# A change to a kernel

A Trainium2 kernel in Tile. Each change is traced through the code before it is run; then its result is given, and at the end why.

## The inputs

From the reference program:

~~~python
D_MODEL = 1024
BATCH = 1
SEQ = 2048
DEPTH = 1
DEC_BATCH = 8
DEC_SEQ = 16
PAST_LEN = 512
CHUNK = 64
Q_BLOCK = 128
EPS = 1e-6
D_SSD = 512
SSD_HEAD_DIM = 64
N_SSD_HEADS = D_SSD // SSD_HEAD_DIM
N_SSD_GROUPS = 2
SSD_HEADS_PER_GROUP = N_SSD_HEADS // N_SSD_GROUPS
D_STATE = 128
SSD_CONV_W = 4
SSD_CONV_DIM = D_SSD + 2 * N_SSD_GROUPS * D_STATE
D_FOX = 512
FOX_HEAD_DIM = 64
N_FOX_HEADS = D_FOX // FOX_HEAD_DIM
FOX_SCALE = FOX_HEAD_DIM ** -0.5
D_MIX = D_SSD + D_FOX
IN_COLS = D_SSD + SSD_CONV_DIM + N_SSD_HEADS + 3 * D_FOX + N_FOX_HEADS
D_FF = 2816
FFN_CONV_W = 3
kernel_name = 'hymba_ssd_fox_convffn_stream_step'
_drawn_inputs = setup_inputs
def setup_inputs(seed: int = 0) -> dict:
    key = jax.random.key(seed)
    ks = jax.random.split(key, 24)
    f32 = jnp.float32
    nrm = lambda k, shape, s=1.0: jax.random.normal(k, shape, f32) * s
    dt0 = jnp.exp(jax.random.uniform(ks[12], (DEPTH, N_SSD_HEADS), f32) * (math.log(0.1) - math.log(0.001)) + math.log(0.001))
    return {
        'x_prompt': nrm(ks[0], (BATCH, SEQ, D_MODEL)),
        'x_sample': nrm(ks[1], (DEC_BATCH, DEC_SEQ, D_MODEL)),
        'cache_fox_k': nrm(ks[2], (DEPTH, DEC_BATCH, PAST_LEN, N_FOX_HEADS, FOX_HEAD_DIM)),
        'cache_fox_v': nrm(ks[3], (DEPTH, DEC_BATCH, PAST_LEN, N_FOX_HEADS, FOX_HEAD_DIM)),
        'cache_fox_logf': jax.nn.log_sigmoid(nrm(ks[4], (DEPTH, DEC_BATCH, PAST_LEN, N_FOX_HEADS)) + 3.0),
        'state_ssd': nrm(ks[5], (DEPTH, DEC_BATCH, N_SSD_HEADS, SSD_HEAD_DIM, D_STATE), 0.5),
        'state_ssd_conv': nrm(ks[6], (DEPTH, DEC_BATCH, SSD_CONV_W - 1, SSD_CONV_DIM)),
        'state_ffn_conv': nrm(ks[7], (DEPTH, DEC_BATCH, FFN_CONV_W - 1, 2 * D_FF)),
        'norm1_g': 1.0 + nrm(ks[8], (DEPTH, D_MODEL), 0.02),
        'w_in': nrm(ks[9], (DEPTH, D_MODEL, IN_COLS), D_MODEL ** -0.5),
        'ssd_conv_w': nrm(ks[10], (DEPTH, SSD_CONV_W, SSD_CONV_DIM), SSD_CONV_W ** -0.5),
        'ssd_conv_b': nrm(ks[11], (DEPTH, SSD_CONV_DIM), 0.02),
        'ssd_dt_bias': dt0 + jnp.log(-jnp.expm1(-dt0)),
        'ssd_a_log': jnp.log(jax.random.uniform(ks[13], (DEPTH, N_SSD_HEADS), f32, 1.0, 16.0)),
        'ssd_d': 1.0 + nrm(ks[14], (DEPTH, N_SSD_HEADS), 0.1),
        'ssd_norm_g': 1.0 + nrm(ks[15], (DEPTH, D_SSD), 0.02),
        'fox_f_bias': jax.random.uniform(ks[16], (DEPTH, N_FOX_HEADS), f32, 1.0, 5.0),
        'w_out': nrm(ks[17], (DEPTH, D_MIX, D_MODEL), D_MIX ** -0.5),
        'norm2_g': 1.0 + nrm(ks[18], (DEPTH, D_MODEL), 0.02),
        'w_up': nrm(ks[19], (DEPTH, D_MODEL, 2 * D_FF), D_MODEL ** -0.5),
        'ffn_conv_w': nrm(ks[20], (DEPTH, FFN_CONV_W, 2 * D_FF), FFN_CONV_W ** -0.5),
        'ffn_conv_b': nrm(ks[21], (DEPTH, 2 * D_FF), 0.02),
        'w_down': nrm(ks[22], (DEPTH, D_FF, D_MODEL), D_FF ** -0.5),
        'final_norm_g': 1.0 + nrm(ks[23], (D_MODEL,), 0.02),
    }
def setup_inputs(seed=0):
    import zlib
    import numpy as np
    out = dict(_drawn_inputs(seed))
    spreads = {}
    factors = {'cache_fox_logf': 8.203,
     'ssd_norm_g': 3.718,
     'norm2_g': 2.874,
     'ffn_conv_b': 4.457,
     'final_norm_g': 8.437}
    for name, (base, spread) in spreads.items():
        noise = np.random.default_rng([zlib.crc32(name.encode()), seed]).standard_normal(out[name].shape)
        drawn = base * np.exp(spread * noise) if base else spread * noise
        out[name] = __import__('jax').numpy.asarray(drawn.astype(out[name].dtype))
    for name, factor in factors.items():
        out[name] = (out[name] * factor).astype(out[name].dtype)
    return out
~~~

## The kernel

This version passes the check below. Parts that the changes do not touch are left out, as marked.

~~~python
from contextlib import ExitStack
import concourse.bass as bass
import concourse.tile as tile
from concourse import mybir
from concourse.masks import make_identity
from concourse._compat import with_exitstack
F32 = mybir.dt.float32
F32R = mybir.dt.float32r
BF16 = mybir.dt.bfloat16
AF = mybir.ActivationFunctionType
ALU = mybir.AluOpType
AX = mybir.AxisListType
PSUM = bass.MemoryType.PSUM
DRAM = bass.MemoryType.DRAM
P = 128
D = 1024
KT = D // P
SEQ = 2048
NB = 8
# ... lines 20 to 22 left out
NTILE = TOK // P
SMP = NTILE - 1
# ... lines 25 to 27 left out
NFF = FF // P
# ... lines 29 to 31 left out
PAD1 = 4
PAD2 = 2
NPART = 4
# ... lines 35 to 40 left out
KB = 4
DQ = "sass"
YB = 9
WB = 6
XB = 1
QB = 4
PB = 5
WA = 3
# ... lines 49 to 54 left out
def hybrid_step(ctx: ExitStack, tc: tile.TileContext, i: dict, o: dict):
    nc = tc.nc
    V, S, G, T = nc.vector, nc.scalar, nc.gpsimd, nc.tensor
    dma, dW, dS, dA = ({"s": nc.sync, "a": nc.scalar, "g": nc.gpsimd}[x].dma_start for x in DQ)
    ctx.enter_context(nc.allow_non_contiguous_dma(reason="small layout moves"))
    dram = ctx.enter_context(tc.tile_pool(name="dram", bufs=1, space=DRAM))
# ... lines 61 to 67 left out
    mix_d = dram.tile([NTILE, P, KT, P], F32, name="mix_d")
# ... lines 69 to 72 left out
    const = ctx.enter_context(tc.tile_pool(name="const", bufs=1))
    ident = const.tile([P, P], F32, name="ident")
# ... lines 75 to 78 left out
    cb = B.enter_context(tc.tile_pool(name="cb", bufs=1, side="right"))
    ones = cb.tile([P, P], F32, name="ones")
    V.memset(ones, 1.0)
    g1c = cb.tile([P, KT], F32, name="g1c")
    nc.scalar.dma_start(g1c, i["g1c"])
    def split(src, hi, lo, heng, leng):
        if heng is S:
            S.copy(hi, src)
        else:
            heng.tensor_copy(hi, src)
        leng.tensor_sub(lo, src, hi.bitcast(F32))
    def split2(src, hi, lo, leng):
        S.copy(hi, src)
        m = src.shape[1] // 2
        for c in (slice(0, m), slice(m, 2 * m)):
            leng.tensor_sub(lo[:, c], src[:, c], hi[:, c].bitcast(F32))
    def rsq(ss, n):
        G.tensor_scalar(ss, ss, 1.0 / n, EPS, op0=ALU.mult, op1=ALU.add)
        G.tensor_tensor(ss, ss, mhalf[:, 0:ss.shape[1]], op=ALU.pow)
# ... lines 98 to 108 left out
    psb = B.enter_context(tc.tile_pool(name="psb", bufs=1, space=PSUM, side="right"))
    ap_ = A.enter_context(tc.tile_pool(name="a", bufs=1, reuse_waits="tile"))
    psa = A.enter_context(tc.tile_pool(name="psa", bufs=1, space=PSUM, reuse_waits="tile"))
    def at(shape, tag, bufs, dt=F32):
        return ap_.tile(shape, dt, tag=tag, name=tag, bufs=bufs)
# ... lines 114 to 117 left out
    def bt_(shape, tag, bufs, dt=F32):
        return bp.tile(shape, dt, tag=tag, name=tag, bufs=bufs)
# ... lines 120 to 125 left out
    def a_head(p):
        first = p == 0
        prev = wins_of[p - 1][-1] if p else None
        wins_of[p] = []
        todo = []
        for e, w in enumerate(part_windows(p)):
            todo.append((e, w, w[0] // P, 2, PAD1, i["xTw"][w[0] // 256]))
            if w[2]:
                todo.append((e, w, SMP, 1, PAD1 + w[1] - w[0], i["xTs"]))
        def load(e, w, c0, n, col, xsrc):
            xTs = []
            for kk in range(0, KT, 4):
                xT = at([P, 4, 256], "qk" if first and e and n == 2 else "xT", 2)
                dma(xT[:, :, :n * P], xsrc[:, kk:kk + 4])
                xTs.append(xT)
            return xTs
        def sizes_by_columns(n, xTs):
            sq = at([P, 2, 4, 256], "cmw", WA)
            for kk in range(2):
                S.activation(sq[:, kk, :, :n * P], xTs[kk][:, :, :n * P], AF.Square)
            pz = tpt()
            for c in range(n):
                for k in range(KT):
                    T.matmul(pz[:, c:c + 1], sq[:, k // 4, k % 4, c * P:(c + 1) * P], ones[:, 0:1], start=k == 0, stop=k == KT - 1)
            ss = at([P, 2], "ss", 4)
# ... lines 151 to 170 stand in the diff
            N = n * P
            if col == PAD1:
                W = win_width(w, PAD1)
                wt = at([P, 2, KT, W], f"nT{e}", 1, F32R)
                if not e and first:
                    V.memset(wt[:, :, :, 0:PAD1].bitcast(F32), 0.0)
                else:
                    pw, pt = wins_of[p][0] if e else prev
                    ed = PAD1 + pw[1] - pw[0]
                    V.tensor_copy(wt[:, :, :, 0:PAD1], pt[:, :, :, ed - PAD1:ed].bitcast(F32))
                wins_of[p].append((w, wt))
            wt = wins_of[p][e][1]
            pr = tpt()
            for c in range(n):
                T.matmul(pr[:, c * P:(c + 1) * P], ones, dgs[c], start=True, stop=True)
            for kk in range(0, KT, 4):
                xT = xTs[kk // 4]
                for k in range(4):
# ... lines 189 to 209 stand in the diff
        xTs = load(*todo[1])
        dgs = diagonals(ss[2:4])
        yield
        yield from rows(*todo[1], xTs, dgs)
        yield
    def gates(p, dtf):
        n = 5 if p == 0 else 4
        cs = [SMP] if p == 0 else []
        t = at([P, 5, 16], "g_t", 1)
        u = at([P, 5, 16], "g_u", 1)
        s = at([P, 5, 16], "g_s", 1)
        z = at([P, 5, 16], "g_z", 1)
        ac = at([P, 5, 16], "g_a", 1)
        t, u, s, z, ac = (x[:, :n] for x in (t, u, s, z, ac))
        V.tensor_add(t, dtf[:, :n], b16[:, None, :].to_broadcast([P, n, 16]))
# ... lines 225 to 230 stand in the diff
        V.tensor_mul(z, s, s)
# ... lines 232 to 237 stand in the diff
        ld = at([P, 5, 16], "g_ld", 1)[:, :n]
        V.tensor_mul(ld[:, :, 0:8], t[:, :, 0:8], abc[:, None, :].to_broadcast([P, n, 8]))
        V.tensor_scalar_mul(ld[:, :, 8:16], t[:, :, 8:16], -1.0)
        lf = at([P, 5, 8], "g_lf", 1)[:, :n]
        V.tensor_copy(lf, ld[:, :, 8:16])
# ... lines 243 to 248 stand in the diff
        T.matmul(pc[:, 128:192], ones, ld[:, 0:4].rearrange("p c x -> p (c x)"), start=True, stop=True)
        if p == 0:
            T.matmul(pc[:, 64:80], btri, ld[:, 4], start=True, stop=True)
            T.matmul(pc[:, 192:208], blk2, ld[:, 4], start=True, stop=True)
        ct = at([P, 2, 5, 16], "g_ct", 1)[:, :, :n]
        V.tensor_copy(ct, pc[:, 0:256].rearrange("p (a c x) -> p a c x", a=2, x=16)[:, :, :n])
        tp_ = at([P, 5, 8], "g_tp", 1)[:, :n]
        V.tensor_sub(tp_, ct[:, 1, :, 0:8], ct[:, 0, :, 0:8])
        regs = [(slice(0, 4), slice(4 * p, 4 * p + 4))] + ([(slice(4, 5), slice(SMP, SMP + 1))] if p == 0 else [])
        for a, b in regs:
            V.tensor_copy(dt_t[:, b], t[:, a, 0:8])
            V.tensor_copy(acs[:, b], ct[:, 0, a, 0:8])
# ... lines 261 to 266 stand in the diff
        pr = tpt()
        T.transpose(pr[0:8 * n, 0:P], an[:, 0:8 * n], ident)
        ar = at([40, P], "g_ar", 1)
        V.tensor_copy(ar[0:8 * n], pr[0:8 * n, 0:P])
        dS(ac_d[4 * p:4 * p + 4].rearrange("c h p -> (c h) p"), ar[0:32])
        if p == 0:
            dS(ac_d[SMP], ar[32:40])
        nf = at([P, 4, 8], "g_nf", 1)
        for c in range(4):
            V.scalar_tensor_tensor(nf[:, c], ct[:, 0, c, 8:16], -1.0, car, op0=ALU.mult, op1=ALU.subtract)
            V.tensor_add(car, car, ct[:, 1, c, 8:16])
        nh = at([P, 2, 32], "g_nh", 1, F32R)
        split(nf.rearrange("p c h -> p (c h)"), nh[:, 0], nh[:, 1], V, V)
        yield
        for a in range(2):
            pr = tpt()
            for c in range(4):
                T.transpose(pr[0:8, c * P:(c + 1) * P], nh[:, a, c * 8:(c + 1) * 8].bitcast(F32), ident)
# ... lines 285 to 293 left out
        T.matmul(pd[:, 0:64], ones, dm.rearrange("p b h -> p (b h)"), start=True, stop=True)
        S.activation(decs.rearrange("p b h -> p (b h)"), pd[:, 0:64], AF.Exp)
        clf = at([P, 512], "xT", 2)
        dma(clf[:, 0:256], i["clf"])
        pc = tpt()
        T.matmul(pc[:, 0:256], tri, clf[:, 0:256], start=True, stop=True)
        T.matmul(pc[:, 256:512], ones, clf[:, 0:256], start=True, stop=True)
        lcs = pc[:, 0:256].rearrange("p (b c h) -> p b c h", c=4, h=8)
        ltt = pc[:, 256:512].rearrange("p (b c h) -> p b c h", c=4, h=8)
        snf = at([P, 512], "xt", XB)[:, 0:256].rearrange("p (b h c) -> p b h c", h=8, c=4)
# ... lines 304 to 309 left out
        split(snf.rearrange("p b h c -> p (b h c)"), snh[:, 0], snh[:, 1], V, V)
        yield
        pr = tpt()
        for a in range(4):
            T.transpose(pr[:, a * P:(a + 1) * P], snh[:, a // 2, (a % 2) * P:(a % 2 + 1) * P].bitcast(F32), ident)
# ... lines 315 to 321 left out
        V.tensor_reduce(ow, ow8, op=ALU.add, axis=AX.X)
        V.scalar_tensor_tensor(ow, ct[:, 0, 4, 8:16], -1.0, ow, op0=ALU.mult, op1=ALU.subtract)
        owh = at([P, 2, 8], "g_owh", 1, F32R)
        split(ow, owh[:, 0], owh[:, 1], V, V)
        yield
        pr = tpt()
# ... lines 328 to 343 stand in the diff
                    a = PAD1 + (c * P if c != SMP else w[1]) - w[0]
                    for k in range(KT):
                        we = wm[k // 4][:, :, k % 4]
                        T.matmul(ps[:, :n], wt[:, 0, k, a:a + P], we[:, 0, :n], start=k == 0, stop=False)
                        T.matmul(ps[:, :n], wt[:, 0, k, a:a + P], we[:, 1, :n], start=False, stop=False)
                        T.matmul(ps[:, :n], wt[:, 1, k, a:a + P], we[:, 0, :n], start=False, stop=k == KT - 1)
                        if k == KT // 2 - 1:
# ... lines 351 to 356 stand in the diff
                vt = at([P, 256], "ev", 3)
                S.copy(vt, ps[:, 0:256])
                dS(o["v"][c][:, half * 256:(half + 1) * 256], vt)
                if half == 1:
                    V.tensor_copy(dtf[:, 4 if c == SMP else c % 4], ps[:, 256:272])
            return f
        def use_z(half):
            def f(ps, c):
                th = at([P, 256], "ev", 3)
                S.activation(th, ps[:, 0:256], AF.Tanh, scale=0.5)
                zt = at([P, 256], "ev", 3)
# ... lines 368 to 385 stand in the diff
                for k in range(KT):
                    wk = wt[:, :, k, PAD1 - pad:PAD1 - pad + W]
                    T.matmul(ps[:, :W], wc[:, 0, k, :], wk[:, 0], start=k == 0, stop=False)
                    T.matmul(ps[:, :W], wc[:, 0, k, :], wk[:, 1], start=False, stop=False)
                    T.matmul(ps[:, :W], wc[:, 1, k, :], wk[:, 0], start=False, stop=k == KT - 1)
                    if k == KT // 2 - 1:
# ... lines 392 to 397 stand in the diff
            def f(ps, w, W):
                n = w[1] - w[0]
                src = ps[:, 0:n]
                cc = slice(w[0] % 512, w[0] % 512 + n)
                S.activation(sp[:, 0, cc], src, AF.Copy, scale=sc)
                V.scalar_tensor_tensor(sp[:, 1, cc], src, sc, sp[:, 0, cc].bitcast(F32), op0=ALU.mult, op1=ALU.subtract)
                if kind:
                    kf = at([P, 256], "ev", 3)
                    S.copy(kf, src)
                    dS(kT_d[pair, :, w[0]:w[1]], kf)
                if w[2]:
                    st = at([P, 256], "ev", 3)
                    S.activation(st[:, 0:P], ps[:, W - P:W], AF.Copy, scale=sc)
                    dS((o["s_fox_kT"] if kind else qs_d)[pair], st[:, 0:P])
                if w[1] % 512:
                    return
                tt = slice(w[1] - 512, w[1])
                for e in range(2):
                    h = 2 * pair + e
                    hi, lo = (sp[e * 64:(e + 1) * 64, a].bitcast(F32) for a in range(2))
                    dS((k1_d if kind else q1_d)[h, 0, :, tt], hi if kind else lo)
                    dS((k1_d if kind else q1_d)[h, 1, :, tt], lo if kind else hi)
                    dS((k2_d if kind else q2_d)[h, 0:64, tt], hi)
            return f
        def use_x(ct):
            def f(ps, w, W):
                n = w[1] - w[0]
                ac = at([P, 384], "cac", 2)
                th = at([P, 384], "cth", 2)
                off = W - PAD1
                S.activation(ac[:, :off], ps[:, PAD1:W], AF.Identity, scale=cw1[:, ct, 3:4], bias=cw1[:, ct, 4:5])
                for j in range(3):
                    V.scalar_tensor_tensor(ac[:, 0:n], ps[:, 1 + j:1 + j + n], cw1[:, ct, j:j + 1], ac[:, 0:n],
                                           op0=ALU.mult, op1=ALU.add)
                if w[2]:
                    for j in range(3):
                        a = (3 - j) * NB
                        V.scalar_tensor_tensor(ac[:, n + a:off], ps[:, PAD1 + n:W - a], cw1[:, ct, j:j + 1], ac[:, n + a:off],
                                               op0=ALU.mult, op1=ALU.add)
                    V.tensor_add(ac[:, n:n + 24], ac[:, n:n + 24], sc1[:, ct].rearrange("p t b -> p (t b)"))
                S.activation(th[:, :off], ac[:, :off], AF.Tanh)
                V.scalar_tensor_tensor(th[:, :off], th[:, :off], 1.0, ac[:, :off], op0=ALU.add, op1=ALU.mult)
                c0 = w[0] // P
                dS(xb_d[c0:c0 + 2, :, ct, :].rearrange("c p t -> p c t"), th[:, 0:256].rearrange("p (c t) -> p c t", t=P))
                if w[2]:
                    dS(xb_d[SMP, :, ct, :], th[:, 256:384])
                    V.tensor_copy(cs1[:, ct, 3:27], ps[:, W - 24:W])
# ... lines 445 to 459 stand in the diff
    def ssd_chunk(c):
        smp = c == SMP
        xb = bt_([P, 8, P], "xb", 1)
        dma(xb, xb_d[c])
        zt = bt_([P, 512], "zt", 1)
# ... lines 465 to 470 stand in the diff
        pb = pss()
        for g in range(2):
            T.transpose(pb[:, g * P:(g + 1) * P], xb[:, 4 + g], ident)
        for g in range(2):
# ... lines 475 to 478 left out
        S.copy(bt, pb[:, 0:256])
# ... lines 480 to 486 left out
        for k in range(4):
            T.transpose(px[:, k * P:(k + 1) * P], xb[:, k], ident)
# ... lines 489 to 493 left out
        G.tensor_mul(h3(xe), h3(xd), b8(te[:, c]))
        yield
        yield
        py = pss()
        for h in range(8):
            for hf in range(2):
                T.matmul(py[hf * 64:(hf + 1) * 64, h * 64:(h + 1) * 64], sg[:, h, hf * 64:(hf + 1) * 64],
# ... lines 501 to 512 left out
        else:
            for b in range(NB):
                s0 = bt_([P, 512], "k12", KB)
                dma(s0, i["s0T"][b])
# ... lines 517 to 536 left out
        V.scalar_tensor_tensor(yt, yt, 0.5, zt, op0=ALU.mult, op1=ALU.mult)
        yield
        ss = bt_([P, 2], "ss", 2)
# ... lines 540 to 543 left out
        for g in range(2):
            gs = slice(g * 256, (g + 1) * 256)
# ... lines 546 to 554 left out
    def load_k(h, kb):
        k12 = bt_([P, 2, 528], "k12", KB, F32R)
# ... lines 557 to 560 left out
    def load_ks(h, kb):
        ks = bt_([P, 512], "ks", 3, F32R)
# ... lines 563 to 580 left out
    def s_phase(h, qb, done, rest):
# ... lines 582 to 584 left out
        for kb in range(qb + 1):
            ks = load_ks(h, kb)
# ... lines 587 to 614 left out
    late, chores, exps = [], [], []
# ... lines 616 to 620 left out
    def t_phase(h, qb, q12, yl, dn):
# ... lines 622 to 635 left out
        for kb in order:
            kk = load_k(h, kb)
            vr = load_v(h, kb)
            for jj in range(4):
# ... lines 640 to 649 left out
                first = kb == qb and jj == 0
                while len(late) >= (3 if late and late[0][0] == "first" else 2):
                    kind, a, x = late.pop(0)
                    if kind == "first":
                        a.append(psb.tile([P, 512], F32, tag="pv", name="pv", bufs=1))
# ... lines 655 to 657 left out
    def t_rest():
        while late:
            kind, a, x = late.pop(0)
# ... lines 661 to 663 left out
    def attention():
        done, rest = [], []
# ... lines 666 to 673 left out
        for n, (p, h) in enumerate(heads):
# ... lines 675 to 683 left out
            nxt = size[n + 1] if n + 1 < len(heads) else 0
            for _ in t_phase(h, p, done[n], yl, dn):
                k += 1
                if chores:
                    chores.pop(0)()
                while at_s < cum + size[n] + nxt * k // size[n] + LEAD:
                    next(ahead, None)
# ... lines 691 to 693 left out
            while len(done) <= n + 1 < len(heads):
                next(ahead, None)
        t_rest()
    def sample_attention():
        ex = bt_([P, 8, NT], "yt", 1)
        keep = bt_([P, NT], "keep", 1)
        G.affine_select(ex, bh3, pattern=[[-NT, 8], [-1, NT]], compare_op=ALU.is_ge, fill=0.0, base=0, channel_multiplier=1)
# ... lines 701 to 706 left out
        G.affine_select(e3, o3[0:8], pattern=[[-1, 8], [0, NT]], compare_op=ALU.is_equal, fill=0.0, base=0, channel_multiplier=1)
# ... lines 708 to 717 left out
        dma(qTs, qs_d.rearrange("j p t -> p j t"))
        kTs = bt_([P, 4, P], "yt", 1)
        dma(kTs, o["s_fox_kT"].rearrange("j p t -> p j t"))
        qbd = bt_([P, NB, 4, 2 * NT], "q12", QB)
        V.memset(qbd, 0.0)
        for e in range(2):
            rs = slice(e * 64, (e + 1) * 64)
            for j in range(4):
                V.tensor_copy(qbd[rs, :, j, e * NT:(e + 1) * NT], qTs[rs, j].rearrange("p (t b) -> p b t", b=NB))
        for b in range(NB):
            for a in range(2):
                dma(nfb[32 * a:32 * a + 8, 0:PAST].bitcast(F32), sf_d[a, b])
                V.tensor_copy(nfb[32 * a:32 * a + 8, PAST:], nfs[:, a].rearrange("p (t b) -> p b t", b=NB)[:, b])
            kT, vc = [], []
            for a in range(2):
                kt = bt_([P, 2, PAST + NT], "k12", KB)
                dma(kt[:, :, 0:PAST], i["ckT"][b, 2 * a:2 * a + 2].rearrange("j p k -> p j k"))
                V.tensor_copy(kt[:, :, PAST:], kTs.rearrange("p j (t b) -> p j b t", b=NB)[:, 2 * a:2 * a + 2, b])
                kT += [kt[:, 0], kt[:, 1]]
            vn = bt_([NT, 512], "yl", 2)
            dma(vn, o["v"][SMP].rearrange("(t b) d -> b t d", b=NB)[b])
            for a in range(2):
# ... lines 740 to 745 stand in the diff
                for j in range(4):
                    T.matmul(ps[e][32 * j:32 * j + 32, :HW], qbd[:, b, j], kT[j][:, cc], start=True, stop=False,
                             tile_position=(0, 32 * j))
                T.matmul(ps[e][:, :HW], eh, nfb[:, cc], start=False, stop=True)
# ... lines 750 to 756 left out
            for e in range(2):
                S.activation(pr[:, e * HW:(e + 1) * HW], ps[e][:, :HW], AF.Exp, bias=nm[:, 2:3], accum_out=nm[:, 3 + e:4 + e])
# ... lines 759 to 763 left out
            for c in range(4):
                T.transpose(pk[:, c * P:(c + 1) * P], pr[:, c * P:(c + 1) * P], ident)
            pT = bt_([P, 512], "pr", PB)
            S.copy(pT, pk)
            pk = pss()
            T.transpose(pk[0:NT, 0:P], pr[:, PAST:], ident)
# ... lines 770 to 772 left out
            pz = pss()
            for c in range(5):
                for j in range(4):
                    js = slice(j * P, (j + 1) * P)
                    T.matmul(pz[32 * j:32 * j + 32, 0:P], pT[:, c * P + 32 * j:c * P + 32 * j + 32] if c < 4 else pt5[:, 32 * j:32 * j + 32],
                             vc[c][:, js] if c < 4 else vn[:, js], start=c == 0, stop=c == 4, tile_position=(0, 32 * j))
            zs = bt_([P, 64], "zs", 2)
            V.tensor_scalar_mul(zs, pz[:, 0:64], nm[:, 6:7])
            V.scalar_tensor_tensor(zs, pz[:, 64:128], nm[:, 7:8], zs, op0=ALU.mult, op1=ALU.add)
            yield
            pk = pss()
            T.transpose(pk[0:64, 0:P], zs, ident)
            V.tensor_copy(ys.rearrange("p h (t b) -> p h t b", b=NB)[:, :, :, b], pk[0:64, 0:P].rearrange("p (h t) -> p h t", t=NT))
            yield
# ... lines 787 to 793 stand in the diff
            raws[k] = op.tile([P, D], F32, tag="raw", name="raw", bufs=2)
            dma(raws[k], i["w_out"][0, k * P:(k + 1) * P, :])
        load(0)
        load(1)
# ... lines 798 to 815 stand in the diff
        def part(e, k):
            cc = slice(e * 512, (e + 1) * 512)
            T.matmul(ps[e], mx[:, 0, k], wo[k][:, 0, cc], start=k == 0, stop=False)
            T.matmul(ps[e], mx[:, 0, k], wo[k][:, 1, cc], start=False, stop=False)
            T.matmul(ps[e], mx[:, 1, k], wo[k][:, 0, cc], start=False, stop=k == KT - 1)
        with tc.issue_after(after) if after is not None else ExitStack():
            if c >= 12 and c != SMP:
                for k in range(KT):
                    for e in range(2):
                        part(e, k)
            else:
                for e in range(2):
                    for k in range(KT):
# ... lines 829 to 834 stand in the diff
        dS(h_d[c], y)
    ys_ = {}
    nwin = []
    def prep(w, early=False):
        W = win_width(w, PAD2)
        wt = nTp.tile([P, 2, KT, W], F32R, tag="nT", name="nT")
# ... lines 841 to 847 left out
        for c in win_tiles(w):
            col = PAD2 + c * P - w[0] if c != SMP else sb
            nt = tp.tile([P, D], F32, tag="nt", name="nt")
            ss = tp.tile([P, 2], F32, tag="ss", name="ss")
            if early:
                dA(nt, h_d[c])
                for e in range(2):
                    jk = tp.tile([P, 512], F32, tag="ac0", name="ac")
                    S.activation(jk, nt[:, e * 512:(e + 1) * 512], AF.Square, accum_out=ss[:, e:e + 1])
                V.tensor_add(ss[:, 0:1], ss[:, 0:1], ss[:, 1:2])
                src = nt
            else:
                src = yp.tile([P, D], F32, tag="y", name="y")
                dA(src, h_d[c])
                ys_[c] = src
                S.activation(nt, src, AF.Square, accum_out=ss[:, 0:1])
            rsq(ss[:, 0:1], D)
            V.scalar_tensor_tensor(nt, src, ss[:, 0:1], g2B, op0=ALU.mult, op1=ALU.mult)
            for kk in range(2):
                ptt = psm.tile([P, 4, P], F32, tag="mm", name="tp")
                for k in range(4):
                    T.transpose(ptt[:, k, :], nt[:, (4 * kk + k) * P:(4 * kk + k + 1) * P], ident)
                split(ptt, wt[:, 0, 4 * kk:4 * kk + 4, col:col + P], wt[:, 1, 4 * kk:4 * kk + 4, col:col + P], S, V)
        nwin.append((w, wt))
    def load_w(src):
        raw = rp.tile([P, D], F32, tag="raw", name="raw")
        dW(raw, src)
        wr = bp3.tile([P, 2, D], F32R, tag="w", name="wr", bufs=WB)
        split(raw, wr[:, 0], wr[:, 1], S, G)
        return wr
    def up(f, wg, ht, base, w, wt):
# ... lines 879 to 882 left out
        for e in range(2):
            ct = f + e * NFF
            ps = psm.tile([P, 512], F32, tag="mm", name="mm")
            wc = wg[e].rearrange("p a (k c) -> p a k c", c=P)
            mm3(ps, lambda k: wc[:, 0, k, :], lambda k: wc[:, 1, k, :], wt, W, KT)
            ac = tp.tile([P, 512], F32, tag=f"ac{e}", name="ac")
            S.activation(ac[:, :off], ps[:, PAD2:W], AF.Identity, scale=cw2[:, ct, 2:3], bias=cw2[:, ct, 3:4])
            for j in range(2):
                V.scalar_tensor_tensor(ac[:, 0:n], ps[:, j:j + n], cw2[:, ct, j:j + 1], ac[:, 0:n], op0=ALU.mult, op1=ALU.add)
# ... lines 892 to 915 left out
    def finish(c):
        y = ys_.pop(c)
        nt = tp.tile([P, D], F32, tag="nt", name="nt")
        ss = tp.tile([P, 2], F32, tag="ss", name="ss")
        S.activation(nt, y, AF.Square, accum_out=ss[:, 0:1])
# ... lines 921 to 925 left out
    def ffn_part(x):
        part = FPARTS[x]
        tiles = [c for w in part for c in win_tiles(w)]
# ... lines 929 to 969 left out
    G.affine_select(tri, ones, pattern=[[1, P]], compare_op=ALU.is_ge, fill=0.0, base=0, channel_multiplier=-1)
# ... lines 971 to 976 left out
    G.affine_select(btri, blk2, pattern=[[1, P]], compare_op=ALU.is_ge, fill=0.0, base=0, channel_multiplier=-1)
    o3 = ones.rearrange("p (b t) -> p b t", t=NT)
    bh3 = cb.tile([P, 8, NT], F32, name="bh3")
    G.affine_select(bh3, o3, pattern=[[-NT, 8], [0, NT]], compare_op=ALU.is_ge, fill=0.0, base=0, channel_multiplier=1)
    G.affine_select(bh3, bh3, pattern=[[NT, 8], [0, NT]], compare_op=ALU.is_ge, fill=0.0, base=NT - 1, channel_multiplier=-1)
    identb = cb.tile([P, P], BF16, name="identb")
    V.tensor_copy(identb, ident)
    maskT = cb.tile([P, P], BF16, name="maskT")
    V.memset(maskT, 0.0)
    G.affine_select(maskT, maskT, pattern=[[-1, P]], compare_op=ALU.is_ge, fill=NEG, base=0, channel_multiplier=1)
    cw1 = cb.tile([P, 8, 5], F32, name="cw1")
    dma(cw1, i["cw1"])
    V.tensor_scalar_mul(cw1, cw1, 0.5)
    b16 = cb.tile([P, 16], F32, name="b16")
    dma(b16[:, 0:8], i["ssd_dt_bias"][0:1, :].to_broadcast([P, 8]))
    dma(b16[:, 8:16], i["fox_f_bias"][0:1, :].to_broadcast([P, 8]))
    abc = cb.tile([P, 8], F32, name="abc")
    dma(abc, i["ssd_a_log"][0:1, :].to_broadcast([P, 8]))
    S.activation(abc, abc, AF.Exp)
    V.tensor_scalar_mul(abc, abc, -1.0)
    dbc = cb.tile([P, 8], F32, name="dbc")
    dma(dbc, i["ssd_d"][0:1, :].to_broadcast([P, 8]))
    ngB = cb.tile([P, 512], F32, name="ngB")
    dma(ngB, i["ssd_norm_g"][0:1, :].to_broadcast([P, 512]))
# ... lines 1001 to 1013 left out
    s1 = at([P, 512], "xt", XB)[:, 0:192].rearrange("p (k t b) -> p k t b", k=8, b=NB)
    dma(s1, i["st1"])
# ... lines 1016 to 1024 left out
    def constant_rows():
# ... lines 1026 to 1028 left out
        for row, v in ((q2_d[:, 64:66], 0), (q2_d[:, 66:68], 1), (k2_d[:, 66:68], 0)):
            for c in range(4):
                dma(row.rearrange("h r k -> r h k")[:, :, c * 512:(c + 1) * 512], cst[:, v:v + 1].to_broadcast([2, H, 512]))
    def chain(*gs):
        for g in gs:
            yield from g
    def chunks(*cs):
        return chain(*(ssd_chunk(c) for c in cs))
    def part_steps(p):
        body = bodies[p]
        hd = a_head(p + 1) if p + 1 < NPART else None
# ... lines 1040 to 1046 stand in the diff
            return
        next(hd)
        yield ("wait", 1)
        next(hd)
        yield ("wait", 3)
        next(hd)
        yield ("wait", 1)
        next(hd)
        bodies.append(a_body(p + 1))
        for c in bodies[p + 1]:
            if c is None:
                return
            yield c
    def out_steps():
# ... lines 1061 to 1068 stand in the diff
        nonlocal tp, op, pso
        tp = F.enter_context(tc.tile_pool(name="t3", bufs=2, reuse_waits="tile"))
# ... lines 1071 to 1085 stand in the diff
        n = hold = 0
        stage, credit = 0, 0.0
        gen = part_steps(0)
        side, given, total, cnt, side_p = None, 0, 0, 0, -1
        for u in att:
            if u is None:
                credit += 3.0
            else:
                if u != side_p:
                    for _ in side or ():
                        pass
                    side_p = u
                    f, total = sides[u]
# ... lines 1099 to 1101 left out
                while given < total * cnt // (32 * (u + 1)):
                    next(side, None)
                    given += 1
                if hold:
                    hold -= 1
                    continue
                if gen is not None:
                    start = fill[stage - 1][2] if stage else 0
# ... lines 1110 to 1115 stand in the diff
                elif isinstance(c, tuple):
                    hold = c[1]
                else:
                    credit -= c
        for _ in side:
            pass
        if gen is not None:
            for _ in gen:
                pass
    B.close()
    one = F.enter_context(tc.tile_pool(name="o3", bufs=1, side="right", reuse_waits="tile"))
    g2B = one.tile([P, D], F32, name="g2B")
    dA(g2B, i["norm2_g"][0:1, :].to_broadcast([P, D]))
    yp = F.enter_context(tc.tile_pool(name="y3", bufs=YB, side="right", reuse_waits="tile"))
    nTp = F.enter_context(tc.tile_pool(name="nT2", bufs=2, side="right", reuse_waits="tile"))
    psm = F.enter_context(tc.tile_pool(name="psm3", bufs=5, space=PSUM, side="right", reuse_waits="tile"))
    for w, cs in zip(FPARTS[0], ((11, 12, 13), (14, 15))):
        prep(w, True)
        for c in cs:
            for _ in out_proj(c, None if c >= 12 else pv_ins[-1]):
                pass
    gfB = one.tile([P, D], F32, name="gfB")
    dA(gfB, i["final_norm_g"].rearrange("(a d) -> a d", a=1).to_broadcast([P, D]))
    cw2 = one.tile([P, 2 * NFF, 4], F32, name="cw2")
    dA(cw2, i["cw2"])
    s2 = tp.tile([P, 2 * NFF, 2, NB], F32, tag="nt", name="s2")
    dA(s2, i["st2"])
# ... lines 1143 to 1151 left out
    rp = F.enter_context(tc.tile_pool(name="r3", bufs=3, reuse_waits="tile"))
# ... lines 1153 to 1157 left out
def _lay_in(x):
    import numpy as np
    x = {k: np.asarray(v) for k, v in x.items()}
    def tiles_cm(w):
        n = w.shape[1] // P
        return w.reshape(KT, P, n, P).transpose(2, 1, 0, 3)
    def tiles_tm(w):
        return w.reshape(KT, P, w.shape[1]).transpose(1, 0, 2)
    w = x["w_in"][0]
    xs = x["x_sample"].transpose(1, 0, 2).reshape(P, D)
    xp = x["x_prompt"][0]
    a = {
        "xr": np.concatenate([xp, xs]).reshape(NTILE, P, D),
        "xTw": xp.reshape(8, 256, KT, P).transpose(0, 3, 2, 1),
        "xTs": xs.reshape(P, KT, P).transpose(2, 1, 0),
        "w_cm": np.concatenate([tiles_cm(w[:, C_Q:C_K]), tiles_cm(w[:, C_K:C_V]), tiles_cm(w[:, C_X:C_DT])]).reshape(16, P, D),
        "w_tm0": tiles_tm(np.concatenate([w[:, C_V + 256:C_F], w[:, C_DT:C_Q], w[:, C_F:]], axis=1)),
        "w_tm": np.stack([tiles_tm(w[:, c:c + 256]) for c in (C_V, C_Z, C_Z + 256)]),
# ... lines 1176 to 1226 left out
~~~

## The check

Each version is built for the chip and then run in the instruction-level simulator with its race detector on. The run must end, and the outputs must be finite and agree with the reference within bounds. A version can fail by a data race, a semaphore race, a deadlock, NaN or inf, wrong values, a read of memory that it has not written, or a refusal by the build. The simulator fills memory that was never written with NaN and refuses most reads of bytes that still belong to an earlier tile. Tile gives a tile its slot at its first write; tiles of one tag take their slots in the order in which the code first writes them, while other ready work may be reordered; a deadlock over slots is found when the kernel is built. The race detector takes semaphore waits and drains, with what follows from them, as order. Queue order serves between TensorE's matmuls and transposes, except in the row-tile case below; on another engine it does not order a compute instruction's write after an earlier compute instruction's read, whatever the distance. It also counts as data races, when nothing orders them, two engines on one PSUM bank and 32-partition quadrant, reads included; two matmuls from different row tiles of one tiling mode into one bank and quadrant; and two Pool instructions in which different Q7 cores both read or both write the same 16 partitions, the cores being counted from each operand's start partition. A wait on an engine's compute instruction covers its earlier compute instructions. Most reads of SBUF or PSUM bytes last written under another tensor's name are refused, padding included.

## Change 1, to the kernel above

~~~diff
--- before.py
+++ after.py
@@ -151,20 +151,18 @@
             V.tensor_scalar(ss[:, 0:n], pz[:, 0:n], 1.0 / D, EPS, op0=ALU.mult, op1=ALU.add)
             G.tensor_tensor(ss[:, 0:n], ss[:, 0:n], mhalf[:, 0:n], op=ALU.pow)
             return [ss[:, c:c + 1] for c in range(n)]
-        def sizes(c):
-            ss = at([P, 2], "ss", 4)
-            for hf in range(2):
-                xt = at([P, 512], "xt", XB)
-                dA(xt, i["xr"][c][:, hf * 512:(hf + 1) * 512])
-                S.activation(xt, xt, AF.Square, accum_out=ss[:, hf:hf + 1])
-            V.tensor_add(ss[:, 0:1], ss[:, 0:1], ss[:, 1:2])
-            rsq(ss[:, 0:1], D)
-            return ss[:, 0:1]
+        def half_row(n):
+            xt = at([P, 512], "xt", XB)
+            dma(xt, i["xr"][todo[0][2] + n // 2][:, n % 2 * 512:(n % 2 + 1) * 512])
+            return xt
         def diagonals(ss):
             dgs = []
             for x in ss:
                 dg = at([P, P], "dg", 2)
-                S.activation(dg, ident, AF.Identity, scale=x)
+                if first:
+                    V.tensor_scalar_mul(dg, ident, x)
+                else:
+                    S.activation(dg, ident, AF.Identity, scale=x)
                 dgs.append(dg)
             return dgs
         def rows(e, w, c0, n, col, xsrc, xTs, dgs):
@@ -189,21 +187,41 @@
                     V.scalar_tensor_tensor(xT[:, k, :N], xT[:, k, :N], g1c[:, kk + k:kk + k + 1], pr[:, :N],
                                            op0=ALU.mult, op1=ALU.mult)
                 split(xT[:, :, :N], wt[:, 0, kk:kk + 4, col:col + N], wt[:, 1, kk:kk + 4, col:col + N], S,
-                      V if kk else G)
+                      V if kk or first else G)
                 if not kk:
                     yield
         if first:
             for t in todo:
                 xTs = load(*t)
-                dgs = diagonals(sizes_by_columns(t[3], xTs))
+                if t is todo[0]:
+                    wload()
+                    wload()
+                ss = sizes_by_columns(t[3], xTs)
+                if t is todo[0]:
+                    wsplit()
+                dgs = diagonals(ss)
                 yield
                 for _ in rows(*t, xTs, dgs):
                     pass
+                if t is todo[0]:
+                    wsplit()
                 yield
             return
         xTs = load(*todo[0])
-        ss = [sizes(todo[0][2] + c) for c in range(4)]
-        yield
+        xt = half_row(0)
+        yield
+        ss = []
+        for n in range(8):
+            if n % 2 == 0:
+                x = at([P, 2], "ss", 4)
+            S.activation(xt, xt, AF.Square, accum_out=x[:, n % 2:n % 2 + 1])
+            if n < 7:
+                xt = half_row(n + 1)
+            if n % 2:
+                V.tensor_add(x[:, 0:1], x[:, 0:1], x[:, 1:2])
+                rsq(x[:, 0:1], D)
+                ss.append(x[:, 0:1])
+            yield
         dgs = diagonals(ss[0:2])
         yield
         yield from rows(*todo[0], xTs, dgs)
@@ -225,6 +243,7 @@
         V.tensor_scalar_mul(t[:, :, 8:16], t[:, :, 8:16], -1.0)
         S.activation(u, t, AF.Abs)
         S.activation(u, u, AF.Exp, scale=-1.0)
+        yield
         V.tensor_scalar_add(s, u, 2.0)
         V.reciprocal(s, s)
         V.tensor_mul(s, s, u)
@@ -232,6 +251,7 @@
         V.tensor_scalar_mul(ac, z, 1.0 / 17)
         for m in (15, 13, 11, 9, 7, 5, 3):
             V.scalar_tensor_tensor(ac, ac, 1.0 / m, z, op0=ALU.add, op1=ALU.mult)
+        yield
         V.scalar_tensor_tensor(ac, ac, 1.0, s, op0=ALU.add, op1=ALU.mult)
         V.tensor_scalar_max(t, t, 0.0)
         V.scalar_tensor_tensor(t, ac, 2.0, t, op0=ALU.mult, op1=ALU.add)
@@ -243,6 +263,7 @@
         dS(o["logf"][:, 4 * p:4 * p + 4], lf[:, 0:4])
         if p == 0:
             dS(o["logf"][:, SMP], lf[:, 4])
+        yield
         yield
         pc = tpt()
         T.matmul(pc[:, 0:64], tri, ld[:, 0:4].rearrange("p c x -> p (c x)"), start=True, stop=True)
@@ -261,6 +282,7 @@
             S.activation(te[:, b], tp_[:, a], AF.Exp)
             S.activation(ea[:, b], ct[:, 0, a, 0:8], AF.Exp)
         S.activation(dec[:, 4 * p:4 * p + 4], ct[:, 1, 0:4, 0:8], AF.Exp)
+        yield
         yield
         an = at([P, 40], "g_an", 1)
         V.tensor_copy(an[:, 0:8 * n].rearrange("p (c h) -> p c h", h=8), ct[:, 0, :, 0:8])
@@ -328,16 +350,48 @@
         for a in range(2):
             T.transpose(pr[0:8, a * P:(a + 1) * P], owh[:, a].bitcast(F32), ident)
         V.tensor_copy(nfs, pr[0:8, 0:256].rearrange("p (a t) -> p a t", a=2))
+    def queue_of_weights():
+        q = []
+        for p in range(NPART):
+            for x in ("v1", 0, "v0", 4, 1, 5, 2, 6, 3, 7, 8, "z0", 9, "z1", 10, 11, 12, 13, 14, 15):
+                if isinstance(x, int):
+                    q.append((i["w_cm"][x], None))
+                else:
+                    src, n = {"v1": (i["w_tm0"], 272), "v0": (i["w_tm"][0], 256), "z0": (i["w_tm"][1], 256),
+                              "z1": (i["w_tm"][2], 256)}[x]
+                    q += [(src[:, 4 * e:4 * e + 4], n) for e in range(2)]
+        return q
+    wq, raws, tiles, used = queue_of_weights(), [], [], [0]
+    def wload():
+        src, n = wq[len(raws)]
+        raw = at([P, 4 * 272], "craw", 2)
+        raw = raw[:, 0:D].rearrange("p (k c) -> p k c", c=P) if n is None else raw[:, 0:4 * n].rearrange("p (k c) -> p k c", c=n)
+        dma(raw, src.rearrange("p (k c) -> p k c", c=P) if n is None else src)
+        raws.append(raw)
+    def wsplit():
+        j = len(tiles)
+        n = wq[j][1]
+        if n is None:
+            we = at([P, 2, KT, P], "cmw", WA, F32R)
+        else:
+            we = at([P, 2, 4, n], "cmw", WA, F32R)
+        split2(raws[j], we[:, 0], we[:, 1], G)
+        tiles.append(we)
+    def pump():
+        if len(tiles) < len(raws) and len(tiles) - used[0] < WA:
+            wsplit()
+        while len(raws) < len(wq) and len(raws) - len(tiles) < 2:
+            wload()
+    def need(n):
+        while len(tiles) < used[0] + n:
+            if len(raws) == len(tiles):
+                wload()
+            wsplit()
+        return tiles[used[0]:used[0] + n]
     def a_body(p):
         wins = wins_of[p]
-        def proj_tm(src, n, use):
-            wm = []
-            for e in range(2):
-                raw = at([P, 4, 272], "craw", 2)
-                dW(raw[:, :, :n], src[:, 4 * e:4 * e + 4])
-                we = at([P, 2, 4, 272], "cmw", WA, F32R)
-                split2(raw[:, :, :n], we[:, 0, :, :n], we[:, 1, :, :n], G)
-                wm.append(we)
+        def proj_tm(n, use):
+            wm = need(2)
             for w, wt in wins:
                 for c in win_tiles(w):
                     ps = mmt()
@@ -351,6 +405,7 @@
                             yield 1.45
                     use(ps, c)
                     yield 1.45
+            used[0] += 2
         dtf = at([P, 5, 16], "dtf", 1)
         def use_v(half):
             def f(ps, c):
@@ -368,18 +423,8 @@
                 V.scalar_tensor_tensor(zt, th, 1.0, ps[:, 0:256], op0=ALU.add, op1=ALU.mult)
                 dS(z_d[c][:, half * 256:(half + 1) * 256], zt)
             return f
-        yield from proj_tm(i["w_tm0"], 272, use_v(1))
-        gs = gates(p, dtf)
-        next(gs)
-        yield from proj_tm(i["w_tm"][0], 256, use_v(0))
-        def load_cm(ct):
-            raw = at([P, 4 * 272], "craw", 2)
-            dW(raw[:, 0:D], i["w_cm"][ct])
-            wc = at([P, 2, KT, P], "cmw", WA, F32R)
-            split2(raw[:, 0:D].rearrange("p (k c) -> p k c", c=P), wc[:, 0], wc[:, 1], G)
-            return wc
-        def proj_cm(ct, use, pad):
-            wc = load_cm(ct)
+        def proj_cm(use, pad):
+            wc, = need(1)
             for w, wt in wins:
                 W = win_width(w, PAD1) - PAD1 + pad
                 ps = mmt()
@@ -392,6 +437,7 @@
                         yield W * 0.0055
                 use(ps, w, W)
                 yield W * 0.0055
+            used[0] += 1
         def use_qk(kind, pair):
             sc = 0.125 if kind == 0 else 1.0
             sp = at([P, 2, 512], "qk", 2, F32R)
@@ -445,15 +491,27 @@
                 if w[1] == SEQ:
                     V.tensor_copy(cs1[:, ct, 0:3], ps[:, W - 3:W])
             return f
-        for pair in range(4):
-            for ct, kind in ((pair, 0), (4 + pair, 1)):
-                next(gs, None)
-                yield from proj_cm(ct, use_qk(kind, pair), 0)
+        yield from proj_tm(272, use_v(1))
+        gs = gates(p, dtf)
+        def rest():
+            yield from proj_cm(use_qk(0, 0), 0)
+            yield from proj_tm(256, use_v(0))
+            yield from proj_cm(use_qk(1, 0), 0)
+            for pair in range(1, 4):
+                yield from proj_cm(use_qk(0, pair), 0)
+                yield from proj_cm(use_qk(1, pair), 0)
+        for c in rest():
+            next(gs, None)
+            yield c
+        for _ in gs:
+            pass
         yield None
-        for ct in range(8):
-            yield from proj_cm(8 + ct, use_x(ct), PAD1)
-        yield from proj_tm(i["w_tm"][1], 256, use_z(0))
-        yield from proj_tm(i["w_tm"][2], 256, use_z(1))
+        yield from proj_cm(use_x(0), PAD1)
+        yield from proj_tm(256, use_z(0))
+        yield from proj_cm(use_x(1), PAD1)
+        yield from proj_tm(256, use_z(1))
+        for ct in range(2, 8):
+            yield from proj_cm(use_x(ct), PAD1)
         if p == NPART - 1:
             dS(o["conv1"], cs1)
         yield None
@@ -465,6 +523,8 @@
         dma(zt, z_d[c])
         sg = bt_([P, 8, P], "sg", 1)
         dma(sg.rearrange("p h l -> p (h l)"), ac_d[c:c + 1].rearrange("c h p -> c (h p)").to_broadcast([P, D]))
+        yield
+        yield
         for h in range(8):
             S.activation(sg[:, h], sg[:, h], AF.Relu, scale=-1.0, bias=acs[:, c, h:h + 1])
         S.activation(sg, sg, AF.Exp, scale=-1.0)
@@ -740,6 +800,7 @@
                 vt = bt_([P, 2, 528], "k12", KB)
                 dma(vt[:, :, 0:512], i["cv"][b, a * 256:(a + 1) * 256].rearrange("(c p) d -> p c d", p=P))
                 vc += [vt[:, 0], vt[:, 1]]
+            yield
             ps = [pss(), pss()]
             for e in range(2):
                 cc = slice(e * HW, (e + 1) * HW)
@@ -787,7 +848,7 @@
         for h in range(H):
             dS(mix_d[SMP, (h % 2) * 64:(h % 2 + 1) * 64, 4 + h // 2, :], ys[:, h])
     tp = op = pso = None
-    wo = []
+    wo, ready = [], []
     def out_weights():
         raws = {}
         def load(k):
@@ -798,18 +859,26 @@
         yield ("wait", 3)
         for k in range(KT):
             w = op.tile([P, 2, D], F32R, tag="wo", name="wo", bufs=KT)
-            with tc.issue_after(exps[-1]):
-                split2(raws[k], w[:, 0], w[:, 1], G)
+            split(raws[k], w[:, 0], w[:, 1], G, G)
             wo.append(w)
             if k + 2 < KT:
                 load(k + 2)
             yield ("wait", 2)
-    def out_proj(c, after=None):
+    def out_rows(c):
         mr = op.tile([P, KT, P], F32, tag="raw", name="raw", bufs=2)
+        parts = [slice(0, KT - 1), slice(KT - 1, KT)] if 12 <= c < 16 else [slice(0, KT)]
+        for ks in parts:
+            dA(mr[:, ks], mix_d[c][:, ks])
+        yield
         mx = op.tile([P, 2, KT, P], F32R, tag="mx", name="mx", bufs=2)
-        for ks in ([slice(0, KT - 1), slice(KT - 1, KT)] if 12 <= c < 16 else [slice(0, KT)]):
-            dA(mr[:, ks], mix_d[c][:, ks])
+        for ks in parts:
             split(mr[:, ks], mx[:, 0, ks], mx[:, 1, ks], S, V)
+        yield mx
+    def out_proj(c, after=None, mx=None, nxt=None):
+        if mx is None:
+            g = out_rows(c)
+            next(g)
+            mx = next(g)
         y = op.tile([P, D], F32, tag="y", name="y", bufs=1)
         dA(y, i["xr"][c])
         ps = [pso.tile([P, 512], F32, tag="dn", name="dn") for _ in range(2)]
@@ -829,6 +898,8 @@
                         part(e, k)
                         if k % 2:
                             yield 1.36
+                        if e and k == 4 and nxt is not None:
+                            ready.append(next(nxt))
         for e in range(2):
             cc = slice(e * 512, (e + 1) * 512)
             V.tensor_add(y[:, cc], y[:, cc], ps[e])
@@ -1040,7 +1111,7 @@
         for k, c in enumerate(body):
             if c is None:
                 break
-            if k in (12, 40) and hd:
+            if hd and (k >= 8 and k % 2 == 0 and k <= 24 or k == 40):
                 next(hd)
             yield c
         if not hd:
@@ -1061,8 +1132,17 @@
         A.close()
         open_out()
         yield from out_weights()
-        for c in [SMP] + list(range(11)):
-            yield from out_proj(c)
+        cs = [SMP] + list(range(11))
+        g = out_rows(cs[0])
+        next(g)
+        yield ("wait", 3)
+        mx = next(g)
+        for n, c in enumerate(cs):
+            g = out_rows(cs[n + 1]) if n + 1 < len(cs) else None
+            if g:
+                next(g)
+            yield from out_proj(c, None, mx, g)
+            mx = ready.pop() if g else None
     F = ExitStack()
     O = ExitStack()
     def open_out():
@@ -1071,15 +1151,16 @@
         op = O.enter_context(tc.tile_pool(name="op", bufs=1, reuse_waits="tile"))
         pso = O.enter_context(tc.tile_pool(name="pso", bufs=3, space=PSUM, reuse_waits="tile"))
     fill = [(0, 157.0, 20), (1, 140.0, 80), (2, 140.0, 172), (3, 69.0, 216), (4, 132.0, 318)]
-    sides = {0: (sample_attention, 5 * NB + 1), 1: (lambda: chunks(SMP, 0, 1, 2), 49), 2: (lambda: chunks(3, 4, 5, 6, 7), 51),
-             3: (lambda: chunks(*range(8, 16)), 81)}
-    with tc.manual_schedule(engines={nc.tensor.engine}):
+    sides = {0: (sample_attention, 6 * NB + 1), 1: (lambda: chunks(SMP, 0, 1), 45), 2: (lambda: chunks(2, 3, 4, 5, 6), 61),
+             3: (lambda: chunks(*range(7, 16)), 109)}
+    with tc.manual_schedule(engines={e.engine for e in (T,)}):
         bodies = [a_body(0)]
         for k, c in enumerate(bodies[0]):
             if c is None:
                 break
             if k < 4:
                 next(head0)
+            pump()
             if k == 12:
                 constant_rows()
         att = attention()
@@ -1110,6 +1191,8 @@
                     credit += fill[stage][1] / (fill[stage][2] - start)
             while gen is not None and credit > 0 and not hold:
                 c = next(gen, None)
+                if stage < 4:
+                    pump()
                 if c is None:
                     stage += 1
                     gen = (part_steps(stage) if stage < NPART else out_steps()) if stage < len(fill) else None
~~~

### Trace

1. Hunks in order.
 - `sizes` becomes `half_row` (tag `xt`, XB=1, queue `dma`). `diagonals` uses VectorE when `first` (tag `dg`, 2 slots).
 - `rows`: the low half goes to V when `first`.
 - First head: two `wload()` and one `wsplit()` around `sizes_by_columns(todo[0])`, another `wsplit()` after its rows. Later heads square eight half rows, one a yield (tag `ss`, 4).
 - `gates`: four more yields.
 - New weight queue: `wq`, `raws`, `tiles`, `used`; `wload` (tag `craw`, 2), `wsplit` (tag `cmw`, WA=3), `pump`, `need`. `proj_tm` and `proj_cm` take tiles from it.
 - Projections reordered; `gs` is stepped on each yield of `rest()`.
 - `ssd_chunk` and `sample_attention`: extra yields; `sides` recounted.
 - `out_weights`: `issue_after` dropped, G does both halves. `out_proj` split into `out_rows` plus a passed `mx` (tags `raw` and `mx`, 2 each).
 - `part_steps`: more `next(hd)`. `manual_schedule` engine set rewritten with the same engine. `pump()` added in the first-body loop and in the main loop while `stage < 4`.

2. Does the queue order match consumption? Queue per part: v1 (2 halves), 0, v0 (2), 4, 1, 5, 2, 6, 3, 7, 8, z0 (2), 9, z1 (2), 10 to 15. Consumers: `proj_tm(272, use_v(1))`, then `use_qk(0, 0)` (row 0), `use_v(0)`, `use_qk(1, 0)` (row 4), pairs 1 to 3 as 1,5 / 2,6 / 3,7, then `use_x(0)` (8), z0, `use_x(1)` (9), z1, `use_x(2..7)` (10 to 15). Each tile meets its consumer. Widths agree: 272 only for v1, 256 for the others. Closed.

3. Shapes in `wsplit`. For n = 272: `craw` view [P,4,272], `we[:, 0]` [P,4,272]. For n None: [P,8,128] against `[P, 2, KT, P]`. `m = src.shape[1] // 2` gives 2 or 4. GpSimd reads and writes SBUF only. Legal.

4. Slots of `cmw`, run by hand for part 0. This tag also holds `sq = at([P, 2, 4, 256], "cmw", WA)`, so head and weights share 3 slots. `todo` in part 0 has three entries: two windows and the sample tile (`if w[2]: todo.append(...)`; `n = 5 if p == 0 else 4` in `gates` fits the sample rows in part 0). Each entry gives two yields, six in all.
 The loop does `if k < 4: next(head0)`, four steps. The earlier steps are on left-out lines, but the count is bounded: fewer than two would leave `wins_of[0]` without a written window when the body's first matmuls are traced, and more than two would exhaust six yields. So two steps precede the loop, which is todo[0] complete.

5. First writes in code order.
 - Before the loop: sq0, then `wsplit()` as we0, then after the rows `wsplit()` as we1. Now raws = 2, tiles = 2, used[0] = 0.
 - Body starts: `need(2)` finds `tiles[0:2]`, so nothing is added. First matmuls on window 0, first yield.
 - k=0: `next(head0)` runs todo[1] up to its yield, so sq1 is written; it takes the slot sq0 frees after its `T.matmul(pz[...], sq...)`. `pump()`: `len(tiles) < len(raws)` is 2 < 2, false; two `wload()`, raws = 4.
 - k=1: `next(head0)` runs the rows of todo[1]. `pump()`: 2 < 4 and `len(tiles) - used[0] < WA` is 2 - 0 < 3, true, so `wsplit()` writes we2, the tile for `w_cm[0]`. It takes sq1's slot. Live: we0, we1, we2, all three slots.
 - k=2: `next(head0)` runs todo[2] and writes sq2, a fourth tile.

6. Can any of the three be released before sq2? we2 is read only by `proj_cm(use_qk(0, 0), 0)`, traced after the whole of `proj_tm(272, use_v(1))`. we0 and we1 are `wm`, read for every tile of every window: `for w, wt in wins: for c in win_tiles(w)`, `we = wm[k // 4][:, :, k % 4]`. That includes the columns todo[2] fills, whether these are the sample tile or the second window. Two v1 yields per tile (`k == KT // 2 - 1` and after `use`) mean that by k=2 only the second of at least five tiles has begun.
 The matmuls on todo[2]'s columns read `wt`, which `rows` writes from `pr`, from `dgs`, from `ss`, from `pz`, from sq2. So sq2 waits for we0, we1 or we2; we0 and we1 wait for matmuls that need sq2's result; we2 waits for later matmuls. The circle closes.

7. Does any reordering break the circle? Tiles of one tag are first written in code order, so sq2 cannot overtake we2. Whether slots rotate or come from a free list does not matter, as all three hold live tiles. The guard in `pump` counts only weight tiles against WA and not the `sq` tile still to come. The old code wrote sq0, we0, we1, sq1, sq2 here: the next weight tile came only after v1, and sq2 took the slot sq1 left. That agrees with WA = 3 having worked.

8. Remaining places. In later parts the head uses `half_row`, not `sq`, so `cmw` holds weights only and `need` never asks beyond two live tiles plus one. In `half_row`, the single `xt` slot is rewritten after the previous Square, with Tile's waits between. First-part `diagonals` on V has SBUF operands with an SBUF [P,1] scalar: legal.

9. `gates` stepping: `rest()` yields far more often than `gs` does, and `for _ in gs: pass` drains the remainder before `yield None`. The first `next(gs)` follows the v1 projection, so `dtf` has been written. Closed.

10. `out_proj`: the list `ready` is filled at `if e and k == 4` in the second branch only, which serves SMP and 0 to 10, the tiles `out_steps` uses; `ready.pop()` finds one entry each time. `raw` holds at most two row tiles once the weights are split. Closed.

11. Weighing. The one fault is the slot cycle over `cmw` in the first head: sq2 asks for a fourth tile while we0, we1 and the early we2 hold all three. It depends on no timing and lies at the start of the kernel, so the forecast is a deadlock over slots, found when the kernel is built.

Verdict before the run: it deadlocks (chance of passing: 4 in 100).

### Result

The version deadlocked.

~~~text
DeadlockException: Deadlock detected!
Tile v_2917 (needed by I-2918, InstMemset from kernel.py::628) is waiting for a slot of tag 'v' (without tag= or offset=, a tile's tag is its name) of pool 'b' (bufs=3); all of that tag's slots are held by v_1711, v_2269, v_2756.
Tile cm_5666 (needed by I-5667, InstMemset from kernel.py::578) is waiting for a slot of tag 'cm' (without tag= or offset=, a tile's tag is its name) of pool 'b' (bufs=1); all of that tag's slots are held by cm_5549.
Tile xT_719 (needed by I-720, InstDMACopy from kernel.py::319) is waiting for a slot of tag 'xT' (without tag= or offset=, a tile's tag is its name) of pool 'a' (bufs=2); all of that tag's slots are held by xT_325, xT_327.
Tile cmw_329 (needed by I-330, InstActivation from kernel.py::145) is waiting for a slot of tag 'cmw' (without tag= or offset=, a tile's tag is its name) of pool 'a' (bufs=3); all of that tag's slots are held by cmw_134, cmw_159, cmw_306.
Tile craw_490 (needed by I-491, InstDMACopy from kernel.py::369) is waiting for a slot of tag 'craw' (without tag= or offset=, a tile's tag is its name) of pool 'a' (bufs=2); all of that tag's slots are held by craw_271, craw_310.
Tile nT0_2734 (needed by I-2735, InstTensorCopy from kernel.py::178) is waiting for a slot of tag 'nT0' (without tag= or offset=, a tile's tag is its name) of pool 'a' (bufs=1); all of that tag's slots are held by nT0_142.
If the tiles on a line above must be live at the same time, raise bufs= for their tag or give some of them another tag.
  line 1306, in kernel: with _tile.TileContext(nc, schedule_with_timeline_sim=True) as tc:
~~~

## Trying a fix

Steps 5 and 6 found it: cmw_329 is the third head square, line 145; cmw_134 and cmw_159 are the v1 halves, cmw_306 the early split. The repair tried here keeps `pump()` from splitting before that square is written; the first-body loop alone has this overlap.

~~~diff
--- before.py
+++ after.py
@@ -1161,5 +1161,6 @@
             if k < 4:
                 next(head0)
-            pump()
+            if k > 2:
+                pump()
             if k == 12:
                 constant_rows()
~~~

The last square is now written while only the two v1 halves hold `cmw`, so it takes the previous square's slot. The first load comes at k=3 and the next split at k=4, after the head's last step. Later heads write no square. The remaining risk was hidden: the new yield in `sample_attention` leaves four `k12` tiles live at `KB = 4` beside the attention's own; counted steps resume it before another head's load. Chance of passing: 77 in 100.

The patched version passed the check.

The run confirms that holding `pump()` back until k=3 removes the deadlock; the patched version was not run on a chip. The patch cures the fault and puts off the early prefetch by three yields: two loads from k=0 to k=3, one split and one load from k=1 to k=4. Holding back only the split would keep the two loads at k=0; that version was not run. "Later heads write no square" holds for `cmw` alone: `S.activation(xt, xt, AF.Square` writes them in `xt`. The forecast's count of `sample_attention` steps guessed at left-out yields.

## Why change 1 failed

By the check's slot rule, a tile gets its slot at its first write, in code order within a tag. So `WA` has to cover the weight tiles and the head's squares that are live at once, while `pump()` counts the weight tiles alone. The third square found all three slots held by weight tiles whose last readers are v1 matmuls on the columns that this square feeds, or matmuls after them. Before the change, `proj_tm` wrote only its two halves here, and the next weight tile was first written after v1, which left one slot for each square in turn.

On a chip. The build stops while the instructions are being ordered, so no program exists and nothing reaches a chip.

The trace in hindsight. The forecast was right, and by the real cause; steps 5 and 6 decided it, and they hold. Step 5 leaves out one action: after the `wsplit()` at k=1, raws = 4 and tiles = 3, so 4 - 3 < 2 allows one more `wload()`. That fits `craw_310` coming shortly after `cmw_306`. Step 4 rested on left-out lines, since the steps of `head0` before the loop are not printed; the ids agree with its two steps. The patched version keeps the code behind the doubts closed in steps 8 to 10, and it passed.

To carry over. When a prefetch of weight tiles is added to a tag that another producer also draws from, list that tag's first writes in code order across both, and check that the prefetch limit leaves a slot, in turn where they can share one, for each tile that the held weights' own readers depend on.
